# Retention state buffers moved between weight slots: in-place decode state, relocated decayed keys, and an earlier load of the first query weights

A Trainium2 kernel in raw Bass, reviewed for correctness before it was run.

## The reference

~~~python
import jax
import jax.numpy as jnp
from jax import lax
import numpy as np
D_MODEL = 1024
BATCH = 1
SEQ = 256
DEPTH = 1
DEC_BATCH = 8
DEC_SEQ = 16
PAST_LEN = 512
CHUNK = 64
Q_BLOCK = 128
TOK_BLOCK = 128
EPS = 1e-6
H_A = 8
KVH_A = 2
GRP_A = H_A // KVH_A
DH_A = 64
H_IDX = 8
D_IDX = 64
TOPK_MAX = 256
H_B = 4
DK_B = 64
DV_B = 128
ROT_BASE = 10000.0
W_A = H_A * DH_A
W_B = H_B * DV_B
D_MIX = W_A + W_B
SPLIT_SIZES = (H_A * DH_A, KVH_A * DH_A, KVH_A * DH_A, H_IDX * D_IDX, D_IDX, H_IDX,
               H_B * DK_B, H_B * DK_B, H_B * DV_B, W_B)
D_IN = H_A * DH_A + 2 * KVH_A * DH_A + H_IDX * D_IDX + D_IDX + H_IDX + 2 * H_B * DK_B + H_B * DV_B + W_B
N_KEYS = 128
N_EXPERTS = N_KEYS * N_KEYS
PEER_HEADS = 8
PEER_TOPK = 16
D_PKEY = 256
D_PHALF = D_PKEY // 2
kernel_name = 'hybrid_dsa_retention_peer_stream_step'
def rmsnorm(x, g):
    xf = x.astype(jnp.float32)
    xf = xf * lax.rsqrt(jnp.mean(xf * xf, axis=-1, keepdims=True) + EPS)
    return xf.astype(x.dtype) * g
def project(h, w_in):
    B, T, _ = h.shape
    offs = []
    acc = 0
    for s in SPLIT_SIZES[:-1]:
        acc += s
        offs.append(acc)
    q_a, k_a, v_a, q_i, k_i, w_i, q_b, k_b, v_b, g_b = jnp.split(h @ w_in, offs, axis=-1)
    return (q_a.reshape(B, T, H_A, DH_A), k_a.reshape(B, T, KVH_A, DH_A), v_a.reshape(B, T, KVH_A, DH_A),
            q_i.reshape(B, T, H_IDX, D_IDX), k_i, w_i,
            q_b.reshape(B, T, H_B, DK_B), k_b.reshape(B, T, H_B, DK_B), v_b.reshape(B, T, H_B, DV_B), g_b)
def dsa_block(q, qi, wi, qpos, k_all, v_all, ki_all, kpos, topk):
    B, Tq = q.shape[:2]
    dots = jnp.einsum('bthd,bsd->bths', qi.astype(jnp.float32), ki_all.astype(jnp.float32))
    score = jnp.einsum('bth,bths->bts', wi.astype(jnp.float32), jax.nn.relu(dots))
    allowed = (kpos[None, :] // CHUNK) <= (qpos[:, None] // CHUNK)
    score = jnp.where(allowed[None], score, -jnp.inf)
    top_s, idx = lax.top_k(score, topk)
    valid = jnp.isfinite(top_s)
    gather = jax.vmap(lambda a, i: a[i])
    k_sel = gather(k_all, idx)
    v_sel = gather(v_all, idx)
    qg = q.reshape(B, Tq, KVH_A, GRP_A, DH_A)
    s = jnp.einsum('btkgd,btnkd->btkgn', qg, k_sel).astype(jnp.float32) * (DH_A ** -0.5)
    s = jnp.where(valid[:, :, None, None, :], s, -jnp.inf)
    p = jax.nn.softmax(s, axis=-1)
    o = jnp.einsum('btkgn,btnkd->btkgd', p.astype(v_sel.dtype), v_sel)
    return o.reshape(B, Tq, W_A)
def dsa_prompt(q, qi, wi, k, v, ki):
    B, T = q.shape[:2]
    nb = T // Q_BLOCK
    topk = min(TOPK_MAX, T // 4)
    pos = jnp.arange(T, dtype=jnp.int32)
    def blk(a):
        return a.reshape(B, nb, Q_BLOCK, *a.shape[2:]).swapaxes(0, 1)
    def body(args):
        qb, qib, wib, pb = args
        return dsa_block(qb, qib, wib, pb, k, v, ki, pos, topk)
    o = lax.map(body, (blk(q), blk(qi), blk(wi), pos.reshape(nb, Q_BLOCK)))
    return o.swapaxes(0, 1).reshape(B, T, W_A)
def dsa_sample(q, qi, wi, k, v, ki, cache_k, cache_v, cache_ki):
    P = cache_k.shape[1]
    T = q.shape[1]
    k_all = jnp.concatenate([cache_k, k], axis=1)
    v_all = jnp.concatenate([cache_v, v], axis=1)
    ki_all = jnp.concatenate([cache_ki, ki], axis=1)
    kpos = jnp.arange(P + T, dtype=jnp.int32)
    qpos = P + jnp.arange(T, dtype=jnp.int32)
    topk = min(TOPK_MAX, (P + T) // 4)
    return dsa_block(q, qi, wi, qpos, k_all, v_all, ki_all, kpos, topk)
def rotate(x, pos):
    half = DK_B // 2
    inv = 1.0 / (ROT_BASE ** jnp.linspace(0.0, 1.0, half, dtype=jnp.float32))
    ang = pos.astype(jnp.float32)[:, None] * inv[None, :]
    cos = jnp.cos(ang)[None, :, None, :]
    sin = jnp.sin(ang)[None, :, None, :]
    xf = x.astype(jnp.float32)
    x1, x2 = xf[..., :half], xf[..., half:]
    return jnp.concatenate([x1 * cos - x2 * sin, x1 * sin + x2 * cos], axis=-1)
def retention_chunk(S, q, k, v, lg):
    C = q.shape[1]
    i = jnp.arange(C, dtype=jnp.float32)
    diff = i[:, None] - i[None, :]
    dmask = jnp.where(diff >= 0, jnp.exp(jnp.maximum(diff, 0.0)[None] * lg[:, None, None]), 0.0)
    qk = jnp.einsum('bihd,bjhd->bhij', q, k) * dmask[None]
    intra = jnp.einsum('bhij,bjhv->bihv', qk, v)
    inter = jnp.einsum('bihd,bhdv->bihv', q, S) * jnp.exp((i + 1.0)[:, None] * lg[None, :])[None, :, :, None]
    k_dec = k * jnp.exp((C - 1.0 - i)[:, None] * lg[None, :])[None, :, :, None]
    S_new = jnp.exp(C * lg)[None, :, None, None] * S + jnp.einsum('bjhd,bjhv->bhdv', k_dec, v)
    return intra + inter, S_new
def retention_mix(q_b, k_b, v_b, g_b, pos, S0, chunk):
    B, T = q_b.shape[:2]
    lg = jnp.log(1.0 - 2.0 ** (-5.0 - jnp.arange(H_B, dtype=jnp.float32)))
    q = rotate(q_b, pos)
    k = rotate(k_b, pos) * (DK_B ** -0.5)
    v = v_b.astype(jnp.float32)
    nc = T // chunk
    def to_chunks(a):
        return a.reshape(B, nc, chunk, *a.shape[2:]).swapaxes(0, 1)
    def step(S, inp):
        o, S_new = retention_chunk(S, inp[0], inp[1], inp[2], lg)
        return S_new, o
    S_fin, o = lax.scan(step, S0.astype(jnp.float32), (to_chunks(q), to_chunks(k), to_chunks(v)))
    o = o.swapaxes(0, 1).reshape(B, T, H_B, DV_B)
    mu = jnp.mean(o, axis=-1, keepdims=True)
    var = jnp.mean(jnp.square(o - mu), axis=-1, keepdims=True)
    o = ((o - mu) * lax.rsqrt(var + EPS)).reshape(B, T, W_B)
    return jax.nn.silu(g_b.astype(jnp.float32)) * o, S_fin
def peer(h, w_query, keys1, keys2, exp_u, exp_v):
    T = h.shape[0]
    q = (h @ w_query).reshape(T, PEER_HEADS, 2, D_PHALF).astype(jnp.float32)
    s1 = jnp.einsum('thd,nd->thn', q[:, :, 0], keys1.astype(jnp.float32))
    s2 = jnp.einsum('thd,nd->thn', q[:, :, 1], keys2.astype(jnp.float32))
    v1, i1 = lax.top_k(s1, PEER_TOPK)
    v2, i2 = lax.top_k(s2, PEER_TOPK)
    cand_s = (v1[..., :, None] + v2[..., None, :]).reshape(T, PEER_HEADS, PEER_TOPK * PEER_TOPK)
    cand_i = (i1[..., :, None] * N_KEYS + i2[..., None, :]).reshape(T, PEER_HEADS, PEER_TOPK * PEER_TOPK)
    top_s, sel = lax.top_k(cand_s, PEER_TOPK)
    e_idx = jnp.take_along_axis(cand_i, sel, axis=-1)
    gate = jax.nn.softmax(top_s, axis=-1)
    u = exp_u[e_idx]
    act = jax.nn.gelu(jnp.einsum('thkd,td->thk', u, h).astype(jnp.float32), approximate=False)
    return jnp.einsum('thk,thkd->td', (gate * act).astype(h.dtype), exp_v[e_idx])
def layer_prompt(x, ln1_g, w_in, w_out, ln2_g, pq, pk1, pk2, pu, pv):
    B, T, _ = x.shape
    pos = jnp.arange(T, dtype=jnp.int32)
    h = rmsnorm(x, ln1_g)
    q_a, k_a, v_a, q_i, k_i, w_i, q_b, k_b, v_b, g_b = project(h, w_in)
    o_a = dsa_prompt(q_a, q_i, w_i, k_a, v_a, k_i)
    S0 = jnp.zeros((B, H_B, DK_B, DV_B), jnp.float32)
    o_b, S_fin = retention_mix(q_b, k_b, v_b, g_b, pos, S0, CHUNK)
    x = x + jnp.concatenate([o_a, o_b.astype(x.dtype)], axis=-1) @ w_out
    h2 = rmsnorm(x, ln2_g)
    nb = (B * T) // TOK_BLOCK
    f = lax.map(lambda hb: peer(hb, pq, pk1, pk2, pu, pv), h2.reshape(nb, TOK_BLOCK, D_MODEL))
    x = x + f.reshape(B, T, D_MODEL)
    return x, k_a, v_a, k_i, S_fin.astype(x.dtype)
def layer_sample(x, ck, cv, cki, cs, ln1_g, w_in, w_out, ln2_g, pq, pk1, pk2, pu, pv):
    B, T, _ = x.shape
    P = ck.shape[1]
    pos = P + jnp.arange(T, dtype=jnp.int32)
    h = rmsnorm(x, ln1_g)
    q_a, k_a, v_a, q_i, k_i, w_i, q_b, k_b, v_b, g_b = project(h, w_in)
    o_a = dsa_sample(q_a, q_i, w_i, k_a, v_a, k_i, ck, cv, cki)
    o_b, S_new = retention_mix(q_b, k_b, v_b, g_b, pos, cs, T)
    x = x + jnp.concatenate([o_a, o_b.astype(x.dtype)], axis=-1) @ w_out
    h2 = rmsnorm(x, ln2_g)
    f = peer(h2.reshape(B * T, D_MODEL), pq, pk1, pk2, pu, pv)
    x = x + f.reshape(B, T, D_MODEL)
    return x, k_a, v_a, k_i, S_new.astype(cs.dtype)
def setup_inputs(seed: int = 0) -> dict:
    key = jax.random.key(seed)
    ks = jax.random.split(key, 16)
    def nrm(k, shape, s):
        return jax.random.normal(k, shape, jnp.float32) * s
    return {
        'x_prompt': nrm(ks[0], (BATCH, SEQ, D_MODEL), 1.0),
        'x_sample': nrm(ks[1], (DEC_BATCH, DEC_SEQ, D_MODEL), 1.0),
        'cache_attn_k': nrm(ks[2], (DEPTH, DEC_BATCH, PAST_LEN, KVH_A, DH_A), 1.0),
        'cache_attn_v': nrm(ks[3], (DEPTH, DEC_BATCH, PAST_LEN, KVH_A, DH_A), 1.0),
        'cache_idx_k': nrm(ks[4], (DEPTH, DEC_BATCH, PAST_LEN, D_IDX), 1.0),
        'state_retention': nrm(ks[5], (DEPTH, DEC_BATCH, H_B, DK_B, DV_B), 0.5),
        'ln1_g': 1.0 + nrm(ks[6], (DEPTH, D_MODEL), 0.02),
        'w_in': nrm(ks[7], (DEPTH, D_MODEL, D_IN), D_MODEL ** -0.5),
        'w_out': nrm(ks[8], (DEPTH, D_MIX, D_MODEL), D_MIX ** -0.5),
        'ln2_g': 1.0 + nrm(ks[9], (DEPTH, D_MODEL), 0.02),
        'peer_w_query': nrm(ks[10], (DEPTH, D_MODEL, PEER_HEADS * D_PKEY), D_MODEL ** -0.5),
        'peer_keys1': nrm(ks[11], (DEPTH, N_KEYS, D_PHALF), D_PHALF ** -0.5),
        'peer_keys2': nrm(ks[12], (DEPTH, N_KEYS, D_PHALF), D_PHALF ** -0.5),
        'peer_u': nrm(ks[13], (DEPTH, N_EXPERTS, D_MODEL), D_MODEL ** -0.5),
        'peer_v': nrm(ks[14], (DEPTH, N_EXPERTS, D_MODEL), PEER_HEADS ** -0.5),
        'ln_final_g': 1.0 + nrm(ks[15], (D_MODEL,), 0.02),
    }
def reference(x_prompt, x_sample, cache_attn_k, cache_attn_v, cache_idx_k, state_retention,
              ln1_g, w_in, w_out, ln2_g, peer_w_query, peer_keys1, peer_keys2, peer_u, peer_v, ln_final_g):
    xp = x_prompt
    xs = x_sample
    kp, vp, kip, sp = [], [], [], []
    ksm, vsm, kism, ssm = [], [], [], []
    for l in range(DEPTH):
        xp, k_a, v_a, k_i, S_p = layer_prompt(xp, ln1_g[l], w_in[l], w_out[l], ln2_g[l], peer_w_query[l],
                                              peer_keys1[l], peer_keys2[l], peer_u[l], peer_v[l])
        kp.append(k_a)
        vp.append(v_a)
        kip.append(k_i)
        sp.append(S_p)
        xs, k_s, v_s, ki_s, S_s = layer_sample(xs, cache_attn_k[l], cache_attn_v[l], cache_idx_k[l],
                                               state_retention[l], ln1_g[l], w_in[l], w_out[l], ln2_g[l],
                                               peer_w_query[l], peer_keys1[l], peer_keys2[l], peer_u[l], peer_v[l])
        ksm.append(k_s)
        vsm.append(v_s)
        kism.append(ki_s)
        ssm.append(S_s)
    y_prompt = rmsnorm(xp, ln_final_g)
    y_sample = rmsnorm(xs, ln_final_g)
    return (y_prompt, y_sample,
            jnp.stack(kp), jnp.stack(vp), jnp.stack(kip), jnp.stack(sp),
            jnp.stack(ksm), jnp.stack(vsm), jnp.stack(kism), jnp.stack(ssm))
_drawn_inputs = setup_inputs
def setup_inputs(seed=0):
    import zlib
    import numpy as np
    out = dict(_drawn_inputs(seed))
    spreads = {}
    factors = {}
    for name, (base, spread) in spreads.items():
        noise = np.random.default_rng([zlib.crc32(name.encode()), seed]).standard_normal(out[name].shape)
        drawn = base * np.exp(spread * noise) if base else spread * noise
        out[name] = jnp.asarray(drawn.astype(out[name].dtype))
    for name, factor in factors.items():
        out[name] = (out[name] * factor).astype(out[name].dtype)
    return out
~~~

## The kernel before

This version passed the check below.

Parts that the change does not touch are left out, as marked.

~~~python
from contextlib import ExitStack
import numpy as np
import concourse.bass as bass
from concourse import mybir
F32 = mybir.dt.float32
BF16 = mybir.dt.bfloat16
U32 = mybir.dt.uint32
ALU = mybir.AluOpType
ACT = mybir.ActivationFunctionType
AX = mybir.AxisListType
P = 128
D = 1024
KC = D // P
TILES = 3
NTOK = TILES * P
STREAMS, STEPS, PAST = 8, 16, 512
HA, KVH, GRP, DH = 8, 2, 4, 64
HI = 8
HB, DK, DV = 4, 64, 128
CHUNK = 64
TOPK = (64, 64, 132)
KEYS = (128, 256, 640)
NKV = 2 * P + DH + HI
HP, KP, NK = 8, 16, 128
UNITS = TILES * HP
G = 8
GROUPS = KP // G
EPS = 1e-6
TAKEN = -3.39e38
BARRED = -3.0e38
OFF = -1.0e30
LG = [float(np.log(np.float32(1.0) - np.float32(2.0) ** np.float32(-5.0 - h))) for h in range(HB)]
def constants():
    t = np.arange(P)
    pos = np.stack([t, P + t, PAST + t % STEPS]).astype(np.float32)
    inv = (1.0 / (np.float32(10000.0) ** np.linspace(0.0, 1.0, DK // 2, dtype=np.float32))).astype(np.float32)
    ang = (pos[:, :, None] * inv).astype(np.float32)
    cs = np.stack([np.cos(ang), np.sin(ang)], 1)
    cs = np.stack([cs, cs * np.float32(DK ** -0.5)], 2)
    c = {"cs": cs.transpose(3, 0, 1, 2, 4).reshape(P, -1)}
    lg = np.array(LG)
    kd = np.exp((2 * P - 1 - (np.arange(2)[None, :, None] * P + t[:, None, None])) * lg)
    own = (t[:, None] // STEPS == np.arange(STREAMS)[None, :])
    kds = own[:, :, None] * np.exp((STEPS - 1 - t % STEPS)[:, None, None] * lg)
    c["kd"] = np.concatenate([kd.reshape(P, -1), kds.reshape(P, -1)], 1)
    diff = t[None, :] - t[:, None]
    near = np.where(diff[:, None, :] >= 0, np.exp(np.maximum(diff, 0)[:, None, :] * lg[None, :, None]), 0.0)
    far = np.exp((diff + P)[:, None, :] * lg[None, :, None])
    c["dmask"] = np.concatenate([near, far], 2).reshape(P, -1)
    same = (t[None, :] // STEPS == t[:, None] // STEPS)
    c["dmask_s"] = (near * same[:, None, :]).reshape(P, -1)
    half = (t // STEPS % 2)[None, :] == (t[:, None] // DK)
    c["qmask"] = (half[:, None, :] * np.exp((t % STEPS + 1)[None, None, :] * lg[None, :, None])).reshape(P, -1)
    causal = np.where(t[None, :] // CHUNK <= t[:, None] // CHUNK, 0.0, BARRED)
    c["bar"] = np.concatenate([causal, np.where(same, 0.0, BARRED)], 1)
    e8 = np.zeros((P, P))
    e8[DH:DH + HI] = (np.arange(HI)[:, None] == t[None, :] // STEPS)
    c["e8"] = e8
    c["m16"] = (t[:, None] % STEPS == np.arange(STEPS)[None, :])
    c["iota"] = np.broadcast_to(np.arange(KP), (P, KP))
    c["ident"] = np.eye(P)
    c["half"] = np.full((P, HB), -0.5)
    return {k: np.ascontiguousarray(v, dtype=np.float32) for k, v in c.items()}
def build(nc, a, o):
    with ExitStack() as ctx:
        def sb(name, shape, dt=F32):
            return ctx.enter_context(nc.sbuf_tensor(name, shape, dt))
        def sem(name):
            return ctx.enter_context(nc.semaphore(name))
# ... lines 70 to 80 left out
        e8 = sb("e8", [P, P])
        m16 = sb("m16", [P, STEPS])
        iota = sb("iota", [P, KP])
        half4 = sb("half4", [P, HB])
# ... lines 85 to 97 left out
        ps = ctx.enter_context(nc.psum_tensor("ps", [P, 8, 512], F32))
        psf = ps[:, :, :].rearrange("p b n -> p (b n)")
        rowf = rows[:, :, :].rearrange("p g n -> p (g n)")
        wtf = wt[:, :, :].rearrange("p s n -> p (s n)")
        SLOT = KC * 512
        def at(region, off, n):
            return region[:, off:off + n]
        hT = at(rowf, 0, KC * NTOK).rearrange("p (c t) -> p c t", c=KC)
        hnat = at(rowf, 3072, 2 * D).rearrange("p (b n) -> p b n", b=2)
        g1b = at(rowf, 5120, D)
        qaT = at(rowf, 6144, GRP * NTOK).rearrange("p (g t) -> p g t", g=GRP)
        qiT = at(rowf, 7680, HI * NTOK).rearrange("p (g h t) -> p g h t", h=HI, t=STEPS)
        kaT = at(rowf, 10752, NTOK)
        kiwT = at(rowf, 11136, NTOK)
        biasb = at(rowf, 11520, 512).bitcast(BF16)
        bias = (biasb[:, 0:128], biasb[:, 128:384], biasb[:, 384:1024])
        rT = at(rowf, 12288, 1024).rearrange("p (t s n) -> p t s n", t=2, s=4)
        qTd = at(rowf, 13312, 512).rearrange("p (h t) -> p h t", h=HB)
        kTs = at(rowf, 13824, 256).rearrange("p (s t) -> p s t", s=2)
        am0 = at(rowf, 14080, 1024).rearrange("p (h i) -> p h i", h=HB)
        kvnat = at(rowf, 15360, TILES * NKV).rearrange("p (t n) -> p t n", t=TILES)
        vb = at(rowf, 7680, TILES * 512).rearrange("p (t n) -> p t n", t=TILES)
        gs = at(rowf, 9216, TILES * 512).rearrange("p (t n) -> p t n", t=TILES)
        qz = at(rowf, 0, HB * 640).rearrange("p (h n) -> p h n", h=HB)
        qzb = at(rowf, 2560, D).rearrange("p (b k g t) -> p b k g t", b=STREAMS, k=KVH, g=GRP)
        kdn = at(rowf, 3584, 512).rearrange("p (t h d) -> p t h d", t=2, h=HB)
        mixnat = at(rowf, 4096, TILES * 512).rearrange("p (t n) -> p t n", t=TILES)
        rotq2 = at(rowf, 5632, 512).rearrange("p (h b e d) -> p h b e d", h=HB, b=2, e=2)
        WZ = 8 * 144
        wz = at(wtf, 0, TILES * WZ).rearrange("p (t n) -> p t n", t=TILES)
        relu = at(wtf, 3456, 2 * 640).rearrange("p (b n) -> p b n", b=2)
        score = at(wtf, 4736, 640)
        cki = at(wtf, 5376, 2 * PAST).rearrange("p (b n) -> p b n", b=2)
        bar = at(wtf, 6400, 2 * P)
        prob_p = relu
        probT_p = at(wtf, 6656, 1024).rearrange("p (b n) -> p b n", b=2)
        mixT = at(wtf, 2 * SLOT, KC * NTOK).rearrange("p (c t) -> p c t", c=KC)
        am1 = at(wtf, 2 * SLOT + 3072, 512).rearrange("p (h i) -> p h i", h=HB)
        am2 = at(wtf, 2 * SLOT + 3584, 512).rearrange("p (h i) -> p h i", h=HB)
        prod = at(wtf, 3 * SLOT, 1024).rearrange("p (e i q h d) -> p e i q h d", e=2, i=2, q=2, h=HB)
        snew = at(wtf, 3 * SLOT, 2048).rearrange("p (q h v) -> p q h v", q=4, h=HB)
        prob = at(wtf, 3 * SLOT + 2048, 1280).rearrange("p (b n) -> p b n", b=2)
        selb = at(wtf, 3 * SLOT + 3328, 512).bitcast(BF16).rearrange("p (b k t) -> p b k t", b=STREAMS, k=8)
        snp = at(wtf, 3 * SLOT + 3840, 256).rearrange("p (q v) -> p q v", q=2)
        probT = at(wtf, 4 * SLOT + 2048, 1280).rearrange("p (b n) -> p b n", b=2)
        dmask_s = at(wtf, 3 * SLOT + 2048, 512)
        kz = at(wtf, 5 * SLOT, 2048).rearrange("p (q h e d) -> p q h e d", q=4, h=HB, e=2)
        s0 = at(wtf, 5 * SLOT + 2048, 2048).rearrange("p (q h v) -> p q h v", q=4, h=HB)
        ckv = [at(wtf, 4 * SLOT + b % 7 * 1024, 1024) if b in (0, 1, 7) else
               at(rowf, 12288 + (b - 2) * 1024, 1024) if b < 5 else at(rowf, (b - 5) * 1024, 1024)
               for b in range(STREAMS)]
        PLACE = (2, 3, 4, 0, 1, 5, 6, 7)
        row = [rows[:, place, :] for place in PLACE]
        diag = dmask[:, :, :].rearrange("p h (i n) -> p (h i) n", n=P)
        gfb = at(wtf, 2048, D)
        rot = at(work, 3072, TILES * 512).rearrange("p (t h e d) -> p t h e d", t=TILES, h=2 * HB, e=2)
        h2 = (at(work, 0, D), at(wtf, 1024, D))
        h2T = at(work, 1024, D).rearrange("p (c t) -> p c t", c=KC)
        qT = at(work, 2048, 512).rearrange("p (b e t) -> p b e t", b=2, e=2)
        rest = (at(work, 2560, P), at(work, 4480, P))
        cand = at(work, 2688, 256)
        cand2 = at(work, 2944, 256)
        hot = at(work, 3200, 512).rearrange("p (e k r) -> p e k r", e=2, k=KP)
        hoti = at(work, 3712, 512).rearrange("p (e k r) -> p e k r", e=2, k=KP)
        top = at(work, 4224, 32).rearrange("p (e k) -> p e k", e=2)
        topi = at(work, 4256, 32).bitcast(U32).rearrange("p (e k) -> p e k", e=2)
        topf = at(work, 4288, 32).rearrange("p (e k) -> p e k", e=2)
        best = at(work, 4320, KP)
        besti = at(work, 4336, KP).bitcast(U32)
        rank = at(work, 4352, 32).bitcast(U32).rearrange("p (e k) -> p e k", e=2)
        rankf = at(work, 4384, 32).rearrange("p (e k) -> p e k", e=2)
        half_id = at(work, 4416, 32).rearrange("p (e k) -> p e k", e=2)
        ebest = at(work, 4448, 2 * KP).rearrange("p (b k) -> p b k", b=2)
        NAMES = ["kv", "qi", "qa", "vb", "gb", "qkb", "out0", "out1", "q0", "q1", "q2", "q3"]
        w_in = {n: sem("w_" + n) for n in NAMES}
        x_in = [sem(f"x_in{t}") for t in range(TILES)]
        g1_in, ident_in, small_in, bar_in, keys_in = (sem(n) for n in ("g1_in", "ident_in", "small_in", "bar_in", "keys_in"))
        gf_in, s0_in, dms_in = sem("gf_in"), sem("s0_in"), sem("dms_in")
        cki_in = [sem(f"cki_in{i}") for i in range(2)]
        ckv_in = [sem(f"ckv_in{i}") for i in range(STREAMS)]
        out_done = sem("out_done")
        sqd, msd, rsd, hready, x1_done = (sem(n) for n in ("squares", "mean_square", "rstd", "h_ready", "x1_done"))
        ht_ps, ht_act, ht_dve = sem("ht_ps"), sem("ht_act"), sem("ht_dve")
        proj, proj_act, proj_dve = sem("proj"), sem("proj_act"), sem("proj_dve")
        kt_ps, kt_sb = sem("kt_ps"), sem("kt_sb")
        w_ps, wz_zero, wz_set = sem("w_ps"), sem("wz_zero"), sem("wz_set")
        dots, relued, combined, scored, biased = (sem(n) for n in ("dots", "relued", "combined", "scored", "biased"))
        rt_ps, rt_sb, s_ps, s_masked = sem("rt_ps"), sem("rt_sb"), sem("s_ps"), sem("s_masked")
        zeroed, kdec, qz_set, qzb_set, sel_set = (sem(n) for n in ("zeroed", "kdec", "qz_set", "qzb_set", "sel_set"))
        o_ps, o_norm, o_var, o_rstd, sp_ps, sp_sb, ss_ps, ss_sb = (sem(n) for n in (
            "o_ps", "o_norm", "o_var", "o_rstd", "sp_ps", "sp_sb", "ss_ps", "ss_sb"))
        mt_ps, mt_sb, q_twice = sem("mt_ps"), sem("mt_sb"), sem("q_twice")
        sc_ps, smax, expd, pscaled, pt_ps, pt_sb, pv_ps, pv_sb = (sem(n) for n in (
# ... lines 191 to 198 left out
        slot_of = {"kv": 0, "qi": 1, "qa": 2, "vb": 3, "gb": 4, "qkb": 5, "out0": 0, "out1": 1,
                   "q0": 5, "q1": 3, "q2": 4, "q3": 2}
        width = {"kv": NKV}
        def wv(name):
            w = width.get(name, 512)
            return wt[:, slot_of[name], 0:KC * w].rearrange("p (c n) -> p c n", c=KC)
        def load_w(eng, name):
            w = width.get(name, 512)
            eng.dma_start(wt[:, slot_of[name], 0:KC * w], a["w_" + name]).then_inc(w_in[name], 16)
        UN = ([("kv", "n", t) for t in range(TILES)] + [("qi", "t", j) for j in range(4)]
              + [("qa", "t", g) for g in range(GRP)] + [("vb", "n", t) for t in range(TILES)]
              + [("qkb", "n", t) for t in range(TILES)] + [("gb", "n", t) for t in range(TILES)])
        QKB = 14
        def taken(n):
            if QKB <= n < QKB + TILES:
                return proj_dve, n - QKB + 1
            return proj_act, n + 1 - (TILES if n > QKB else 0)
        PROMPT_ATT = 2 * GRP
        ATT = [(t, g) for t in range(2) for g in range(GRP)] + [(2, b) for b in range(STREAMS)]
        def q_psum(u):
            return ps[:, 2 + u % 2, 0:256] if u else ps[:, 7, 0:256]
        def sc_psum(u):
            return ps[:, 4 + u % 2, 0:256] if u else ps[:, 7, 256:512]
        PROMPT_AFTER = {11: (0,), 12: (1,), 13: (2,), 14: (3, 4), 15: (5, 6), 16: (7,)}
        block = ctx.enter_context(nc.Block())
        @block.sync
        def _(sp):
            sp.dma_start(x[:, 0, :], a["x"][0]).then_inc(x_in[0], 16)
            sp.dma_start(g1b, a["ln1_g"].partition_broadcast(P)).then_inc(g1_in, 16)
            sp.dma_start(ident[:], a["ident"]).then_inc(ident_in, 16)
            sp.dma_start(half4[:], a["half"]).then_inc(ident_in, 16)
            for t in (1, 2):
                sp.dma_start(x[:, t, :], a["x"][t]).then_inc(x_in[t], 16)
            load_w(sp, "kv")
            load_w(sp, "qi")
            for name, dst in (("e8", e8[:]), ("m16", m16[:]), ("iota", iota[:]), ("kd", kd[:]),
                              ("cs", cs[:, :, :, :, :].rearrange("p a b c d -> p (a b c d)")),
                              ("dmask", dmask[:, :, :].rearrange("p a b -> p (a b)")),
                              ("qmask", qmask[:, :, :].rearrange("p a b -> p (a b)"))):
                sp.dma_start(dst, a[name]).then_inc(small_in, 16)
            for name in ("qa", "vb", "qkb", "gb"):
                load_w(sp, name)
            sp.dma_start(keysT[:, :, :].rearrange("p a b -> p (a b)"), a["keysT"]).then_inc(keys_in, 16)
            sp.dma_start(g2b[:], a["ln2_g"].partition_broadcast(P)).then_inc(keys_in, 16)
            sp.wait_ge(proj, 7)
            sp.dma_start(bar, a["bar"]).then_inc(bar_in, 16)
            sp.wait_ge(proj, 14)
            sp.dma_start(dmask_s, a["dmask_s"]).then_inc(dms_in, 16)
            sp.wait_ge(proj, 17)
            for e in range(2):
                sp.dma_start(s0[64 * e:64 * e + 64, :, :, :], a["s0"][e]).then_inc(s0_in, 16)
            sp.wait_ge(biased, 3)
            sp.wait_ge(pv_ps, PROMPT_ATT)
            load_w(sp, "out0")
            load_w(sp, "out1")
            sp.wait_ge(proj_act, 3)
            for t in range(TILES):
                for k, (c0, c1) in enumerate(((0, P), (P, 2 * P), (2 * P, 2 * P + DH))):
                    sp.dma_start(o["kv"][t][k], kvnat[:, t, c0:c1]).then_inc(out_done, 16)
            sp.wait_ge(sp_sb, 2)
            sp.dma_start(o["state_p"], snp).then_inc(out_done, 16)
            sp.wait_ge(ss_sb, HB)
            for e in range(2):
                sp.dma_start(o["state_s"][e], snew[64 * e:64 * e + 64, :, :, :]).then_inc(out_done, 16)
            load_w(sp, "q0")
            sp.wait_ge(out_done, 16 * 12)
            sp.wait_ge(pv_sb, 2 * len(ATT))
            load_w(sp, "q1")
            load_w(sp, "q2")
            sp.wait_ge(wout, TILES)
            load_w(sp, "q3")
            sp.dma_start(gfb, a["ln_final_g"].partition_broadcast(P)).then_inc(gf_in, 16)
            for t in range(TILES):
                sp.wait_ge(y_out, t + 1)
                sp.dma_start(o["y"][t], x[:, t, :]).then_inc(out_done, 16)
            sp.wait_ge(out_done, 16 * 15)
        @block.gpsimd
        def _(pool):
            def take_rstd(n):
                pool.wait_ge(msd, n + 1)
                pool.tensor_tensor(rstd[:, n:n + 1], ms[:, n:n + 1], half4[:, 0:1], ALU.pow).then_inc(rsd, 1)
            pool.wait_ge(ident_in, 32)
            for n in range(TILES):
                take_rstd(n)
            pool.wait_ge(proj, 3)
            pool.memset(at(wtf, 0, TILES * WZ), 0.0).then_inc(wz_zero, 1)
            pool.wait_ge(proj, 7)
            for b in range(STREAMS):
                if b >= 2:
                    pool.wait_ge(dots, 16 + b - 1)
                pool.dma_start(cki[0:DH, b % 2, :], a["cki"][b]).then_inc(cki_in[b % 2], 16)
            def load_ckv(b):
                for k in range(2):
                    pool.dma_start(ckv[b][:, k * PAST:(k + 1) * PAST], a["ckv"][b][k]).then_inc(ckv_in[b], 16)
            def group_rstd(t):
                pool.wait_ge(o_var, t + 1)
                pool.tensor_tensor(rstd4[:], veps[:], half4[:], ALU.pow).then_inc(o_rstd, 1)
            group_rstd(0)
            pool.wait_ge(proj, len(UN))
# ... lines 298 to 302 left out
            group_rstd(2)
            pool.wait_ge(o_ps, TILES)
            for b in range(2, STREAMS - 1):
                load_ckv(b)
            pool.wait_ge(pv_ps, PROMPT_ATT + 1)
            load_ckv(STREAMS - 1)
            def gathers(par, g, unit, first=False):
# ... lines 310 to 313 left out
                for s in range(G):
# ... lines 315 to 321 left out
                    if s == 7 and first:
                        pool.wait_ge(out_done, 16 * 12)
                    if not first:
                        pool.wait_ge(acc, (g - 1) * G + s + 1)
# ... lines 326 to 347 left out
        def _(pe):
# ... lines 349 to 495 left out
            for t in range(2):
                pe.wait_ge(proj_dve, t + 1)
                for s in range(4):
                    last = tr(ps[:, t, s * P:(s + 1) * P], rot[:, t, 2 * s:2 * s + 2, :, :])
# ... lines 500 to 524 left out
            for h in range(HB):
                last = mm(ps[:, 0, h * P:(h + 1) * P], am0[:, h, 0:P], vb[:, 0, h * P:(h + 1) * P])
            last.then_inc(o_ps, 1)
            unit(QKB + TILES + 2)
            def retained_1():
                pe.wait_ge(s_masked, 3)
                for h in range(HB):
                    mm(ps[:, 1, h * P:(h + 1) * P], am0[:, h, P:2 * P], vb[:, 0, h * P:(h + 1) * P], True, False)
                    last = mm(ps[:, 1, h * P:(h + 1) * P], am1[:, h, :], vb[:, 1, h * P:(h + 1) * P], False, True)
                last.then_inc(o_ps, 1)
            def states_s():
                pe.wait_ge(kdec, 4)
                pe.wait_ge(s_masked, 4)
                pe.wait_ge(*taken(len(UN) - 1))
                for q in range(4):
                    for h in range(HB):
                        last = mm(ps[:, 4 + q, h * P:(h + 1) * P], kz[:, q, h, :, :], vb[:, 2, h * P:(h + 1) * P])
                last.then_inc(ss_ps, 1)
            def retained_2():
                pe.wait_ge(x1_done, 1)
                pe.wait_ge(qz_set, HB)
                pe.wait_ge(s0_in, 32)
                for h in range(HB):
                    mm(ps[:, 2, h * P:(h + 1) * P], am2[:, h, :], vb[:, 2, h * P:(h + 1) * P], True, False)
                    for q in range(4):
                        last = mm(ps[:, 2, h * P:(h + 1) * P], qz[:, h, q * P:(q + 1) * P], s0[:, q, h, :], False, q == 3)
                last.then_inc(o_ps, 1)
            def state_p():
                for q in range(2):
# ... lines 554 to 600 left out
                    pe.wait_ge(topped, u - 1)
                pe.wait_ge(q_sb, u + 1)
                for e in range(2):
                    last = mm(sc_psum(u)[:, e * P:(e + 1) * P], qT[:, u % 2, e, :], keysT[:, e, :])
                last.then_inc(sc2_ps, 1)
            def y_start(t):
                if t > 0:
                    pe.wait_ge(y_read, t)
                else:
                    pe.wait_ge(topped, 1)
                pe.wait_ge(x1_done, t + 1)
                for e in range(2):
                    last = mm(ps[:, 6 + e, :], ident[:], x[:, t, e * 512:(e + 1) * 512], True, False)
                last.then_inc(y_init, 1)
            def add_expert(n, s, stop=False):
                pe.wait_ge(diagd, n + 1)
                for e in range(2):
                    last = mm(ps[:, 6 + e, :], diag[:, s, :], row[s][:, D + e * 512:D + (e + 1) * 512], False, stop)
                last.then_inc(acc, 1)
                return last
            def picks(u):
                final = u % HP == HP - 1
                if final:
                    for s in range(G):
                        add_expert(u * KP + s, s)
                    for s in range(G):
                        add_expert(u * KP + G + s, s, s == G - 1)
                else:
                    with pe.Fori(0, GROUPS) as i:
                        for s in range(G):
                            add_expert(i * G + (u * KP + s), s)
            mix_t(0)
            out_proj(0, 2)
            retained_1()
            states_s()
            retained_2()
            state_p()
            h2_t(0, 4)
            pe.wait_ge(keys_in, 32)
            query(0)
            query_scores(0)
            mix_t(1)
            mix_t(2)
            att_scores(PROMPT_ATT)
            att_scores(PROMPT_ATT + 1)
            for n in range(PROMPT_ATT, len(ATT)):
                att_out(n)
            pe.wait_ge(expd, len(ATT))
            pe.wait_ge(pv_sb, 2 * len(ATT))
            for u in (1, 2):
                query(u)
                query_scores(u)
            for u in range(UNITS):
                t, h = divmod(u, HP)
                if h == 0:
                    y_start(t)
                picks(u)
                if u + 3 < UNITS:
                    query(u + 3)
                    query_scores(u + 3)
                if u + 1 < TILES:
                    out_proj(u + 1, 0)
                if h == HP - 4 and t + 1 < TILES:
                    h2_t(t + 1, 0)
        @block.scalar
        def _(act):
            def A(*args, **kw):
                return nc.scalar.activation(*args, **kw)
            def copy(out, in_):
                return A(out, in_, ACT.Copy)
# ... lines 671 to 681 left out
            def take(n):
# ... lines 683 to 687 left out
                elif name == "qi":
                    for e in range(2):
                        ins = copy(qiT[0:64, :, 2 * i + e, :],
                                   src[64 * e:64 * e + 64, 0:NTOK].rearrange("p (g t) -> p g t", t=STEPS))
                    ins.then_inc(proj_act, 1)
                elif name == "qa":
# ... lines 694 to 723 left out
            def att_take(n):
# ... lines 725 to 737 left out
                for k in range(KVH):
# ... lines 739 to 741 left out
                    else:
                        copy(mixT[r, 0:GRP, 2 * P + i * STEPS:2 * P + (i + 1) * STEPS],
                             ps[r, 6, k * 64:(k + 1) * 64].rearrange("p (g t) -> p g t", g=GRP)).then_inc(pv_sb, 1)
            for n in range(7, QKB + TILES):
# ... lines 746 to 820 left out
        def _(dve):
            V = nc.vector
# ... lines 823 to 852 left out
            for t in range(TILES):
                then(V.tensor_tensor(
                    wz[:, t, :].rearrange("p (g s) -> p g s", s=144)[:, :, 0:STEPS],
                    ps[:, 2, t * P:(t + 1) * P].rearrange("p (g s) -> p g s", g=8),
                    m16[:].rearrange("p (a s) -> p a s", a=1).broadcast_to([P, 8, STEPS]), ALU.mult), wz_set)
            def att_max(n):
                t, i = ATT[n]
# ... lines 860 to 911 left out
            def rotate(t):
# ... lines 913 to 920 left out
                V.tensor_tensor(dst[:, :, :, 0, :], prod[:, 0, 0, :, :, :], prod[:, 1, 1, :, :, :], ALU.subtract)
                then(V.tensor_tensor(dst[:, :, :, 1, :], prod[:, 0, 1, :, :, :], prod[:, 1, 0, :, :, :], ALU.add), proj_dve)
            rotate(0)
            att_step(3)
# ... lines 925 to 941 left out
            then(V.tensor_tensor(by_parity(am2), ps[:, 4:6, 256:512].rearrange("p e (i n) -> p e i n", i=2),
                                 by_parity(dmask_s.rearrange("p (h i) -> p h i", h=HB)), ALU.mult), s_masked)
            def group_norm(t):
                dve.wait_ge(o_ps, t + 1)
                for h in range(HB):
                    ins = V.bn_stats(out=bn6[:, h, :], in_=ps[:, t, h * P:(h + 1) * P])
                then(ins)
                for h in range(HB):
                    ins = V.bn_aggr(out=mv[:, h, :], in_=bn6[:, h, :])
                then(ins)
                then(V.tensor_scalar(veps[:], mv[:, :, 1], EPS, None, ALU.add), o_var)
                dve.wait_ge(o_rstd, t + 1)
                for h in range(HB):
                    ins = V.tensor_scalar(mixnat[:, t, h * P:(h + 1) * P], ps[:, t, h * P:(h + 1) * P],
                                          mv[:, h, 0:1], rstd4[:, h:h + 1],
                                          ALU.subtract, ALU.mult)
                then(ins)
                then(V.tensor_tensor(mixnat[:, t, :], mixnat[:, t, :], gs[:, t, :], ALU.mult), o_norm)
            group_norm(0)
            for t in range(2):
                then(V.tensor_tensor(kdn[:, t, :, :], rot[:, t, HB:2 * HB, :, :].rearrange("p h e d -> p h (e d)"),
                                     kd[:, t * HB:(t + 1) * HB].rearrange("p (h a) -> p h a", a=1).broadcast_to([P, HB, DK]),
                                     ALU.mult), kdec)
            for e in range(2):
                decay = kd[:, 2 * HB:].rearrange("p (q e h a) -> p q e h a", q=4, e=2, a=1)[:, :, e, :, :]
                then(V.tensor_tensor(kz[:, :, :, e, :], rot[:, 2:3, HB:2 * HB, :, :].rearrange(
                    "p q h e d -> p q h (e d)").broadcast_to([P, 4, HB, DK]), decay.broadcast_to([P, 4, HB, DK]), ALU.mult), kdec)
            then(V.tensor_copy(selb, ident_bf[:].rearrange("p (b a t) -> p b a t", b=STREAMS, a=1).broadcast_to(
                [P, STREAMS, 8, STEPS])), sel_set)
            dve.wait_ge(zeroed, 1)
            dve.wait_ge(rt_sb, 4)
            for h in range(HB):
                then(V.tensor_tensor(qz[:, h, :].rearrange("p (q n) -> p q n", q=4)[:, :, 0:2 * STEPS],
                                     qTd[:, h, :].rearrange("p (q n) -> p q n", q=4),
                                     qmask[:, h, :].rearrange("p (q n) -> p q n", q=4), ALU.mult), qz_set)
            for k in range(KVH):
                r = slice(64 * k, 64 * k + 64)
                then(V.tensor_copy(qzb[r, :, k, :, :], qaT[r, :, 2 * P:3 * P].rearrange("p g (b t) -> p b g t", b=STREAMS)), qzb_set)
            def carry_states():
                dve.wait_ge(ss_ps, 1)
                for h in range(HB):
                    then(V.scalar_tensor_tensor(snew[:, :, h, :], s0[:, :, h, :], float(np.exp(STEPS * LG[h])),
                                                ps[:, 4:8, h * P:(h + 1) * P], ALU.mult, ALU.add), ss_sb)
            def add_mix(t, bank):
                dve.wait_ge(wout, t + 1)
                then(V.tensor_tensor(x[:, t, :], psf[:, bank * 512:(bank + 2) * 512], x[:, t, :], ALU.add), x1_done)
            def h2_take(t, bank):
                dve.wait_ge(h2t_ps, t + 1)
                then(V.tensor_copy(h2T[:, 4:8, :], ps[:, bank + 1, :].rearrange("p (c t) -> p c t", c=4)), h2t_dve)
            def top16_halves(u):
                dve.wait_ge(sc2_ps, u + 1)
                s = [sc_psum(u)[:, e * P:(e + 1) * P] for e in range(2)]
                for e in range(2):
                    ins = V.max(out=top[:, e, 0:8], in_=s[e])
                then(ins)
                for e in range(2):
                    ins = V.match_replace(out=rest[e], in_to_replace=top[:, e, 0:8], in_values=s[e], imm_value=TAKEN)
                then(ins)
                for e in range(2):
                    ins = V.max(out=top[:, e, 8:16], in_=rest[e])
                for e in range(2):
                    ins = V.max_index(topi[:, e, 0:8], top[:, e, 0:8], s[e])
                then(ins, topped)
                for e in range(2):
                    ins = V.max_index(topi[:, e, 8:16], top[:, e, 8:16], rest[e])
                then(ins)
                then(V.tensor_copy(topf, topi))
            def top16_pairs(u):
                c4 = cand.rearrange("p (i j) -> p i j", i=KP)
                then(V.tensor_tensor(c4, top[:, 0, :].rearrange("p (i a) -> p i a", a=1).broadcast_to([P, KP, KP]),
                                     top[:, 1:2, :].broadcast_to([P, KP, KP]), ALU.add))
                if u >= 1:
                    dve.wait_ge(gexp, u)
                then(V.max(out=best[:, 0:8], in_=cand))
                then(V.match_replace(out=cand2, in_to_replace=best[:, 0:8], in_values=cand, imm_value=TAKEN))
                then(V.max(out=best[:, 8:16], in_=cand2))
# ... lines 1018 to 1020 left out
            def top16_ids(u):
# ... lines 1022 to 1025 left out
                    ins = (V.tensor_tensor(hot[:, e, :, :], rankf[:, e, :].rearrange("p (k a) -> p k a", a=1).broadcast_to([P, KP, KP]),
                                         iota[:].rearrange("p (a r) -> p a r", a=1).broadcast_to([P, KP, KP]), ALU.is_equal))
                then(ins)
                for e in range(2):
                    ins = (V.tensor_tensor(hoti[:, e, :, :], hot[:, e, :, :], topf[:, e:e + 1, :].broadcast_to([P, KP, KP]), ALU.mult))
                then(ins)
                then(V.tensor_reduce(half_id, hoti, AX.X, ALU.add))
                dve.wait_ge(gexp, u + 1)
                then(V.reciprocal(rgsum[:], gsum[:, u % 2:u % 2 + 1]))
                then(V.tensor_scalar(gates[:, u * KP:(u + 1) * KP], ebest[:, u % 2, :], rgsum[:], None, ALU.mult))
                then(V.scalar_tensor_tensor(ids[:, u * KP:(u + 1) * KP], half_id[:, 0, :], float(NK), half_id[:, 1, :],
                                            ALU.mult, ALU.add), picked)
            def top16(u):
                top16_halves(u)
                top16_pairs(u)
                top16_ids(u)
            def picks(u):
                t = u // HP
                def scaled(n, s):
                    dve.wait_ge(gelued, n + 1)
                    V.tensor_scalar(diag[:, s, :], ident[:], zact[:, s:s + 1], gates[:, bass.ds(n, 1)],
                                    ALU.mult, ALU.mult).then_inc(diagd, 1)
                with dve.Fori(0, GROUPS) as i:
                    for s in range(G):
                        dve.wait_ge(landed[s], (i + (u * GROUPS + 1)) * 16)
                        V.tensor_tensor_reduce(row[s][:, 0:D], row[s][:, 0:D], h2[t % 2], 1.0, 0.0, ALU.mult, ALU.add,
                                               zdot[:, s:s + 1]).then_inc(dotted, 1)
                        if s > 0:
                            scaled(i * G + (u * KP + s - 1), s - 1)
                    scaled(i * G + (u * KP + G - 1), G - 1)
            add_mix(0, 2)
            dve.wait_ge(keys_in, 32)
            mean_square(TILES)
            normed(h2[0], TILES, 0, g2b[:], hready)
            carry_states()
            group_norm(1)
            h2_take(0, 4)
            group_norm(2)
            top16_halves(0)
            att_max(PROMPT_ATT)
            att_max(PROMPT_ATT + 1)
            att_scale(PROMPT_ATT)
            for n in range(PROMPT_ATT, len(ATT)):
                att_step(n)
                if n == PROMPT_ATT + 1:
                    top16_pairs(0)
                if n == PROMPT_ATT + 3:
                    top16_ids(0)
            top16(1)
            for u in range(UNITS):
                t, h = divmod(u, HP)
                picks(u)
                if h == HP - 1:
                    dve.wait_ge(acc, (u + 1) * KP)
                    then(V.tensor_copy(x[:, t, :], psf[:, 6 * 512:8 * 512]), y_read)
                if u in (1, 2):
                    add_mix(u, 0)
                if u + 2 < UNITS:
                    top16(u + 2)
                if u == 2:
                    mean_square(TILES + 1)
                    mean_square(TILES + 2)
                if h == HP - 5 and t + 1 < TILES:
                    normed(h2[(t + 1) % 2], TILES + t + 1, t + 1, g2b[:], hready)
                if h == 2 and t > 0:
                    dve.wait_ge(gf_in, 16)
                    normed(x[:, t - 1, :], 2 * TILES + t - 1, t - 1, gfb, y_out)
                if h == HP - 1:
                    mean_square(2 * TILES + t)
                if h == HP - 4 and t + 1 < TILES:
                    h2_take(t + 1, 0)
            normed(x[:, TILES - 1, :], 3 * TILES - 1, TILES - 1, gfb, y_out)
def kernel(x_prompt, x_sample, cache_attn_k, cache_attn_v, cache_idx_k, state_retention, ln1_g, w_in, w_out, ln2_g,
# ... lines 1099 to 1111 left out
    arrays = {
# ... lines 1113 to 1119 left out
        "ckv": np.stack([np.asarray(cache_attn_k)[0].reshape(STREAMS, PAST, P).transpose(0, 2, 1),
                         np.asarray(cache_attn_v)[0].reshape(STREAMS, 4, P, P).transpose(0, 2, 1, 3).reshape(
                             STREAMS, P, PAST)], 1),
        "s0": np.asarray(state_retention)[0].reshape(4, 2, HB, DK, DV).transpose(1, 3, 0, 2, 4),
        "uv": np.concatenate([np.asarray(peer_u)[0], np.asarray(peer_v)[0]], 1),
    }
# ... lines 1126 to 1132 left out
    ins = {k: nc.dram_tensor(f"in_{k}", v.shape, mybir.dt.from_np(v.dtype), kind="ExternalInput").ap()
           for k, v in arrays.items()}
    shapes = {"y": (TILES, P, D), "k": (TILES, P, P), "v": (TILES, P, P), "ki": (TILES, P, DH),
              "state_p": (P, 2, DV), "state_s": (2, DK, 4, HB, DV)}
    outs = {k: nc.dram_tensor(f"out_{k}", s, F32, kind="ExternalOutput").ap() for k, s in shapes.items()}
    outs["kv"] = [[outs["k"][t], outs["v"][t], outs["ki"][t]] for t in range(TILES)]
# ... lines 1139 to 1141 left out
    state_p = r["out_state_p"].reshape(2, DK, 2, DV).transpose(2, 0, 1, 3).reshape(1, 1, HB, DK, DV)
    state_s = r["out_state_s"].transpose(2, 0, 3, 1, 4).reshape(1, STREAMS, HB, DK, DV)
    return (y[:2].reshape(1, 2 * P, D), y[2].reshape(STREAMS, STEPS, D),
            k[:2].reshape(1, 1, 2 * P, KVH, DH), v[:2].reshape(1, 1, 2 * P, KVH, DH), ki[:2].reshape(1, 1, 2 * P, DH),
            np.ascontiguousarray(state_p),
            k[2].reshape(1, STREAMS, STEPS, KVH, DH), v[2].reshape(1, STREAMS, STEPS, KVH, DH),
            ki[2].reshape(1, STREAMS, STEPS, DH), np.ascontiguousarray(state_s))
~~~

## The change

The first block of PEER query weights should arrive much earlier, so slot 5 is cleared of other tenants and `load_w(sp, "q0")` is issued as soon as the qkb projection ends. The incoming retention state `s0` moves to the front of slot 3 and is updated in place, which removes the separate `snew` buffer. The decayed decode keys `kz` move to the back half of slot 4. `retained_2` now runs ahead of `states_s`, and `carry_states` waits for it, so the old state is consumed before it is overwritten.

~~~diff
--- before.py
+++ after.py
@@ -134,16 +134,15 @@
         mixT = at(wtf, 2 * SLOT, KC * NTOK).rearrange("p (c t) -> p c t", c=KC)
         am1 = at(wtf, 2 * SLOT + 3072, 512).rearrange("p (h i) -> p h i", h=HB)
         am2 = at(wtf, 2 * SLOT + 3584, 512).rearrange("p (h i) -> p h i", h=HB)
         prod = at(wtf, 3 * SLOT, 1024).rearrange("p (e i q h d) -> p e i q h d", e=2, i=2, q=2, h=HB)
-        snew = at(wtf, 3 * SLOT, 2048).rearrange("p (q h v) -> p q h v", q=4, h=HB)
+        s0 = at(wtf, 3 * SLOT, 2048).rearrange("p (q h v) -> p q h v", q=4, h=HB)
         prob = at(wtf, 3 * SLOT + 2048, 1280).rearrange("p (b n) -> p b n", b=2)
         selb = at(wtf, 3 * SLOT + 3328, 512).bitcast(BF16).rearrange("p (b k t) -> p b k t", b=STREAMS, k=8)
         snp = at(wtf, 3 * SLOT + 3840, 256).rearrange("p (q v) -> p q v", q=2)
         probT = at(wtf, 4 * SLOT + 2048, 1280).rearrange("p (b n) -> p b n", b=2)
         dmask_s = at(wtf, 3 * SLOT + 2048, 512)
-        kz = at(wtf, 5 * SLOT, 2048).rearrange("p (q h e d) -> p q h e d", q=4, h=HB, e=2)
-        s0 = at(wtf, 5 * SLOT + 2048, 2048).rearrange("p (q h v) -> p q h v", q=4, h=HB)
+        kz = at(wtf, 4 * SLOT + 2048, 2048).rearrange("p (q h e d) -> p q h e d", q=4, h=HB, e=2)
         ckv = [at(wtf, 4 * SLOT + b % 7 * 1024, 1024) if b in (0, 1, 7) else
                at(rowf, 12288 + (b - 2) * 1024, 1024) if b < 5 else at(rowf, (b - 5) * 1024, 1024)
                for b in range(STREAMS)]
         PLACE = (2, 3, 4, 0, 1, 5, 6, 7)
@@ -244,8 +243,10 @@
             sp.dma_start(bar, a["bar"]).then_inc(bar_in, 16)
             sp.wait_ge(proj, 14)
             sp.dma_start(dmask_s, a["dmask_s"]).then_inc(dms_in, 16)
             sp.wait_ge(proj, 17)
+            load_w(sp, "q0")
+            sp.wait_ge(proj_dve, TILES)
             for e in range(2):
                 sp.dma_start(s0[64 * e:64 * e + 64, :, :, :], a["s0"][e]).then_inc(s0_in, 16)
             sp.wait_ge(biased, 3)
             sp.wait_ge(pv_ps, PROMPT_ATT)
@@ -258,10 +259,9 @@
             sp.wait_ge(sp_sb, 2)
             sp.dma_start(o["state_p"], snp).then_inc(out_done, 16)
             sp.wait_ge(ss_sb, HB)
             for e in range(2):
-                sp.dma_start(o["state_s"][e], snew[64 * e:64 * e + 64, :, :, :]).then_inc(out_done, 16)
-            load_w(sp, "q0")
+                sp.dma_start(o["state_s"][e], s0[64 * e:64 * e + 64, :, :, :]).then_inc(out_done, 16)
             sp.wait_ge(out_done, 16 * 12)
             sp.wait_ge(pv_sb, 2 * len(ATT))
             load_w(sp, "q1")
             load_w(sp, "q2")
@@ -631,10 +631,10 @@
                             add_expert(i * G + (u * KP + s), s)
             mix_t(0)
             out_proj(0, 2)
             retained_1()
+            retained_2()
             states_s()
-            retained_2()
             state_p()
             h2_t(0, 4)
             pe.wait_ge(keys_in, 32)
             query(0)
@@ -978,10 +978,11 @@
                 r = slice(64 * k, 64 * k + 64)
                 then(V.tensor_copy(qzb[r, :, k, :, :], qaT[r, :, 2 * P:3 * P].rearrange("p g (b t) -> p b g t", b=STREAMS)), qzb_set)
             def carry_states():
                 dve.wait_ge(ss_ps, 1)
+                dve.wait_ge(o_ps, TILES)
                 for h in range(HB):
-                    then(V.scalar_tensor_tensor(snew[:, :, h, :], s0[:, :, h, :], float(np.exp(STEPS * LG[h])),
+                    then(V.scalar_tensor_tensor(s0[:, :, h, :], s0[:, :, h, :], float(np.exp(STEPS * LG[h])),
                                                 ps[:, 4:8, h * P:(h + 1) * P], ALU.mult, ALU.add), ss_sb)
             def add_mix(t, bank):
                 dve.wait_ge(wout, t + 1)
                 then(V.tensor_tensor(x[:, t, :], psf[:, bank * 512:(bank + 2) * 512], x[:, t, :], ALU.add), x1_done)
@@ -1056,10 +1057,10 @@
             add_mix(0, 2)
             dve.wait_ge(keys_in, 32)
             mean_square(TILES)
             normed(h2[0], TILES, 0, g2b[:], hready)
+            group_norm(1)
             carry_states()
-            group_norm(1)
             h2_take(0, 4)
             group_norm(2)
             top16_halves(0)
             att_max(PROMPT_ATT)
~~~

## The check

The check is the build for the chip, then a run in the instruction-level simulator with its race detector on. The run must end, and the outputs must be finite and agree with the reference within bounds. The ways it can end:

A. it passes
B. a data race: two accesses to the same memory (SBUF, PSUM or DRAM) that nothing orders, a PSUM bank conflict among them
C. a semaphore race: a wait that different increments can meet, or an increment or clear that is not ordered with a wait and can change what the wait sees
D. deadlock or hang: instructions wait on each other for ever, whether the build finds the cycle, the simulator stops, or the run times out
E. NaN or inf turns up in an output or on the way
F. wrong values: finite, but they differ from the reference by more than the check allows
G. a read of memory that was never written or still holds another tile's data, or an access out of bounds
H. the build refuses the kernel: no space, an operand or instruction that the hardware rules do not allow, or a check of the builder such as low-precision accumulation
I. the chip stops the program with an error

## The review, before the run

SLOT is 4096 words. The risk lies in what each moved buffer now lies on top of.

**`kz`, now slot 4, words 2048..4095.**
- Slot 4 holds the `gb` weights. `wv("gb")` splits the slot into eight chunks of 512, so `kz` covers chunks 4 to 7 exactly.
- Those chunks are read by units 17, 18 and 19. PE issues the last one late: `last.then_inc(o_ps, 1)` for tile 0 comes first, then `unit(QKB + TILES + 2)`, which is unit 19.
- DVE writes `kz` after `group_norm(0)` and the two `kdn` products. The waits visible on that path are `dve.wait_ge(o_ps, 1)` and `dve.wait_ge(o_rstd, 1)`.
- The first is met before unit 19 is issued. The second comes from Pool's `group_rstd(0)`, which stands before `pool.wait_ge(proj, len(UN))`.
- The first DVE wait that implies `proj` = 20 is `dve.wait_ge(zeroed, 1)`. It stands after both `kz` writes and after `selb`.
- Prompt attention and the masked scores feed off PE work placed before unit 19, so they give no edge either.
- The Trainium skill ("Trainium Architecture — The Big Picture") says engines run in parallel and synchronise only through semaphores. PE's read of `gb` chunks 4..7 in unit 19 and DVE's write of `kz` therefore have no order.
- In time they are close as well. DVE needs four `bn_stats`, four `bn_aggr`, a Pool round trip and a few short ops, while PE runs eight 512-column matmuls.
- The old home in slot 5 was safe, because its `qkb` weights are finished before `rotate(2)`, whose output `kz` reads, can run. A wait could hide in the elided DVE lines before `am2`, but nothing shown needs one.

**`kz` against `probT`.** They overlap at 4*SLOT+2048. The sample-stream `probT` copies follow PE transposes issued after `states_s`, so PE order covers this. `ckv` 0, 1 and 7 stay below word 2048 of the slot.

**`s0`, now slot 3, words 0..2047.** The `vb` weights are finished by `proj` 17. `prod` overlaps words 0..1023. Each `rotate` increments `proj_dve` on its last read of `prod`, and SP waits for `proj_dve` 3. Safe.

**In-place carry.** `o_ps` is raised once each by tile 0, `retained_1` and `retained_2`. Waiting for `TILES` = 3 thus places the write after PE's last read of `s0`. It also carries `s0_in` 32 to DVE. Output DMAs wait for `ss_sb` 4, and q1 enters slot 3 only after `out_done` 16*12, which is 9 + 1 + 2 DMAs. Safe.

**`q0` in slot 5.** No visible region of slot 5 remains in use, and `proj` 17 closes the `qkb` reads. Safe.

**PE reorder.** `retained_2` no longer follows the `s_masked` 4 wait, but `qz_set` 4 comes later in DVE order than `am2`, so `am2` is covered. Bank 2 is released by `x1_done` 1. `states_s` keeps its own waits for banks 4..7.

**Deadlock.** DVE runs `add_mix(0)`, `group_norm(1)`, `carry_states`. PE runs `out_proj`, `retained_1`, `retained_2`, `states_s`. `retained_2` needs only `x1_done` 1, `qz_set` and `s0_in`, all available before `carry_states`. SP's new wait needs only the three rotations, which do not need `s0`. No cycle found.

**Shapes and numerics.** `kz` is 4*4*2*64 = 2048 words and `s0` is 4*4*128 = 2048 words, so both fit. The in-place `scalar_tensor_tensor` uses the same pattern for input and output. The arithmetic is unchanged.

The least trusted place is the pair of `kz` writes against unit 19. If the detector did not stop the run, the third `gb` tile could be computed from corrupted weights.

Chances: A 0.09, B 0.81, C 0.01, D 0.03, E 0.01, F 0.03, G 0.01, H 0.01, I 0.00.

Forecast: B

## The result

The version failed with a data race.

~~~text
RaceCondition: Single-core race (core 0)
WRITE(wt) without proper synchronization with prior op READ(wt) which is PE instruction #350, but this WRITE is only synchronized with PE instructions through #345.
Prior Instruction I-1382 :  PE Matmult out=[dt.float32@ps_set+3584:[[4096, 128], [1, 512]]] in=[dt.float32@wt_set+18432:[[24576, 128], [1, 512]], dt.float32@rows_set+1792:[[16384, 128], [1, 128]]] start_tensor_calc=False stop_tensor_calc=False tile_size=(128, 128) tile_position=(0, 0) 
Current Instruction I-5164 : DVE TensorTensor wait:S[kdec]>=2 out=[dt.float32@wt_set+18432:[[24576, 128], [128, 16], [1, 64]]] in=[dt.float32@work_set+4352:[[4608, 128], [0, 4], [1, 256]], dt.float32@kd_set+8:[[40, 128], [8, 4], [1, 4], [0, 64]]] op=AluOpType.mult  update:S[kdec]++1
~~~

## The repair

A later version passed the same check. Against the failing version:

~~~diff
--- before.py
+++ after.py
@@ -956,18 +956,19 @@
                                           mv[:, h, 0:1], rstd4[:, h:h + 1],
                                           ALU.subtract, ALU.mult)
                 then(ins)
                 then(V.tensor_tensor(mixnat[:, t, :], mixnat[:, t, :], gs[:, t, :], ALU.mult), o_norm)
             group_norm(0)
             for t in range(2):
                 then(V.tensor_tensor(kdn[:, t, :, :], rot[:, t, HB:2 * HB, :, :].rearrange("p h e d -> p h (e d)"),
                                      kd[:, t * HB:(t + 1) * HB].rearrange("p (h a) -> p h a", a=1).broadcast_to([P, HB, DK]),
                                      ALU.mult), kdec)
+            dve.wait_ge(proj, len(UN))
             for e in range(2):
                 decay = kd[:, 2 * HB:].rearrange("p (q e h a) -> p q e h a", q=4, e=2, a=1)[:, :, e, :, :]
                 then(V.tensor_tensor(kz[:, :, :, e, :], rot[:, 2:3, HB:2 * HB, :, :].rearrange(
                     "p q h e d -> p q h (e d)").broadcast_to([P, 4, HB, DK]), decay.broadcast_to([P, 4, HB, DK]), ALU.mult), kdec)
             then(V.tensor_copy(selb, ident_bf[:].rearrange("p (b a t) -> p b a t", b=STREAMS, a=1).broadcast_to(
                 [P, STREAMS, 8, STEPS])), sel_set)
             dve.wait_ge(zeroed, 1)
             dve.wait_ge(rt_sb, 4)
             for h in range(HB):
~~~

## Why

**The fault.** The change moves `kz` from `5 * SLOT` to `kz = at(wtf, 4 * SLOT + 2048, 2048)`. Slot 4 holds the `gb` weights, eight chunks of 512 words, so `kz` covers chunks 4 to 7. Nothing added to the DVE block makes the `kz` writes wait for the last reader of those weights.

**Reading the message.**
- The prior read is at `wt_set+18432`, and 4 * 4096 + 2048 = 18432. That is the first word of `gb` chunk 4.
- The same matmul reads `rows_set+1792`. `hT` steps 384 words per chunk, and 4 * 384 + 256 = 1792, so it is chunk 4 for token tile 2. It writes `ps_set+3584`, which is bank 7.
- The `gb` unit for tile 2 is number 19, issued by `unit(QKB + TILES + 2)`.
- The current write also starts at `wt_set+18432`. Its `kd_set+8` input matches `kd[:, 2 * HB:]`, and `wait:S[kdec]>=2` places it just after the two `kdn` products. It is the e = 0 write of `kz`.

**Order of events.** PE raises `o_ps` for tile 0 with `last.then_inc(o_ps, 1)` and only then issues unit 19. DVE runs `group_norm(0)`, the two `kdn` products, and then `kz`. Its latest shown link to PE is `dve.wait_ge(o_ps, t + 1)` with t = 0.

If the `o_ps` matmul is #345, chunks 0 to 4 of unit 19 are #346 to #350. The tool reports "only synchronized with PE instructions through #345", which fits. The body of `unit` is left out, so that numbering is an inference.

**Why the old place was safe.** In slot 5, `kz` covered `qkb` weights, which are read by units 14 to 16. `kz` is computed from the rotated output of those same units, so its data dependency already ordered the memory. Nothing in `kz` depends on unit 19.

**The repair.** The single added line is `dve.wait_ge(proj, len(UN))` before the `kz` loop. `UN` has 3 + 4 + 4 + 3 + 3 + 3 = 20 entries, and Pool already waits on the same value. With 20 units counted, unit 19 has read all its weights; units 17 and 18 come earlier on PE. This is a true ordering edge, so it cures the race. It covers the e = 1 write too.

The rest of the change stays in the passing version: `s0` in slot 3, the in-place `carry_states`, the early `q0` load, and the reordering of `retained_2` and `group_norm(1)`. None of it caused this failure.

**Not settled.** The run stopped at the first race, so the e = 1 write was not judged in the failing version. Whether values would have come out wrong is not run.

## On a chip

The harm can be real: DVE could overwrite `gb` chunks 4 to 7 while PE still reads them for tile 2, which would spoil the gate of the decode tokens. Nothing shown here says that the chip would report it. This rests on the code and on the Trainium skill ("Trainium Architecture — The Big Picture"), which says engines are ordered only by semaphores and calls unsynchronised access to the same memory a real hazard. No chip run is shown, and how often the timing would go wrong is unknown.

## The review in hindsight

The review named the fault and the right letter. The deciding step was to place `kz` on `gb` chunks 4 to 7 and find their last reader: "PE issues the last one late: `last.then_inc(o_ps, 1)` for tile 0 comes first, then `unit(QKB + TILES + 2)`". It then checked the DVE waits visible just before `kz` and found that `o_ps` 1 and `o_rstd` 1 can both be met with unit 19 still outstanding. The message shows that pair, down to chunk 4 of tile 2. The comparison with slot 5, where the old reads were finished before the data existed, explained why the earlier version passed.

One step went further than the printed code. The review says `dve.wait_ge(zeroed, 1)` is the first DVE wait that implies `proj` = 20, but the line that raises `zeroed` is left out. `pool.wait_ge(proj, len(UN))` just before the omitted lines suggests it but does not prove it. The forecast did not depend on this, since that wait comes after `kz` in any case.

## What to carry to other kernels

When a buffer moves to another region, list the last reader of what lived there and find the wait that puts the first new write after it. A buffer may have been safe in its old place only because its inputs came from the same work that read the old contents; that cover does not move with it. An increment made before an instruction in one engine's stream says nothing about that instruction having finished, so compare the position of the increment with the position of the last read.
